# A change to a kernel

A Trainium2 kernel in raw Bass. Each change is traced through the code before it is run; then its result is given, and at the end why.

## The inputs

From the reference program:

~~~python
D_MODEL = 2048
BATCH = 1
SEQ = 256
DEPTH = 1
MIX_WIDTH = D_MODEL
POOL_WIDTH = MIX_WIDTH // 2
POOL_WINDOWS = (2, 4, 8, 16)
POOL_GROUP = POOL_WIDTH // len(POOL_WINDOWS)
FOX_WIDTH = MIX_WIDTH - POOL_WIDTH
FOX_HEADS = 8
FOX_HEAD_DIM = FOX_WIDTH // FOX_HEADS
Q_BLOCK = 128
IN_COLS = POOL_WIDTH + 3 * FOX_WIDTH + FOX_HEADS
N_MEM = 256
XATTN_HEADS = 4
XATTN_HEAD_DIM = D_MODEL // XATTN_HEADS
PEER_HEADS = 8
PEER_KEYS = 128
PEER_EXPERTS = PEER_KEYS * PEER_KEYS
PEER_QUERY_DIM = 256
PEER_HALF = PEER_QUERY_DIM // 2
PEER_TOPK = 16
PEER_TOKEN_CHUNK = 128
EPS = 1e-6
kernel_name = "hymba_pool_fox_peer_layer"
_drawn_inputs = setup_inputs
def setup_inputs(seed: int = 0) -> dict:
    key = jax.random.key(seed)
    ks = jax.random.split(key, 24)
    n = jax.random.normal
    D = D_MODEL
    f32 = jnp.float32
    return {
        "x": n(ks[0], (BATCH, SEQ, D), f32),
        "mem": n(ks[1], (BATCH, N_MEM, D), f32),
        "mix_norm": 1.0 + 0.05 * n(ks[2], (DEPTH, D), f32),
        "w_in": n(ks[3], (DEPTH, D, IN_COLS), f32) * D ** -0.5,
        "b_forget": 3.0 + 0.1 * n(ks[4], (DEPTH, FOX_HEADS), f32),
        "pool_w": n(ks[5], (DEPTH, len(POOL_WINDOWS), POOL_GROUP, POOL_GROUP), f32) * POOL_GROUP ** -0.5,
        "pool_scale": 1.0 + 0.1 * n(ks[6], (DEPTH, POOL_WIDTH), f32),
        "w_out": n(ks[7], (DEPTH, MIX_WIDTH, D), f32) * MIX_WIDTH ** -0.5,
        "xattn_norm": 1.0 + 0.05 * n(ks[8], (DEPTH, D), f32),
        "mem_norm": 1.0 + 0.05 * n(ks[9], (DEPTH, D), f32),
        "xattn_wq": n(ks[10], (DEPTH, D, D), f32) * D ** -0.5,
        "xattn_wk": n(ks[11], (DEPTH, D, D), f32) * D ** -0.5,
        "xattn_wv": n(ks[12], (DEPTH, D, D), f32) * D ** -0.5,
        "xattn_wo": n(ks[13], (DEPTH, D, D), f32) * D ** -0.5,
        "peer_norm": 1.0 + 0.05 * n(ks[14], (DEPTH, D), f32),
        "peer_wq": n(ks[15], (DEPTH, D, PEER_HEADS * PEER_QUERY_DIM), f32) * D ** -0.5,
        "peer_sub_keys": n(ks[16], (DEPTH, PEER_HEADS, 2, PEER_KEYS, PEER_HALF), f32) * PEER_HALF ** -0.5,
        "peer_u": n(ks[17], (DEPTH, PEER_EXPERTS, D), f32) * D ** -0.5,
        "peer_v": n(ks[18], (DEPTH, PEER_EXPERTS, D), f32) * 0.3,
        "final_norm": 1.0 + 0.05 * n(ks[19], (D,), f32),
    }
def setup_inputs(seed=0):
    import zlib
    import numpy as np
    out = dict(_drawn_inputs(seed))
    spreads = {}
    factors = {'b_forget': 24.424, 'xattn_norm': 5.683, 'mem_norm': 4.429, 'peer_norm': 6.705}
    for name, (base, spread) in spreads.items():
        noise = np.random.default_rng([zlib.crc32(name.encode()), seed]).standard_normal(out[name].shape)
        drawn = base * np.exp(spread * noise) if base else spread * noise
        out[name] = __import__('jax').numpy.asarray(drawn.astype(out[name].dtype))
    for name, factor in factors.items():
        out[name] = (out[name] * factor).astype(out[name].dtype)
    return out
~~~

## The kernel

This version passes the check below. Parts that the changes do not touch are left out, as marked.

~~~python
import concourse.bass as bass
from concourse import mybir
from contextlib import ExitStack
class Steps:
    def __init__(self, engine, semaphore, passed=None):
        self.engine, self.semaphore, self.passed, self.n = engine, semaphore, passed, 0
    def __call__(self, instruction, apart=False):
        instruction.then_inc(self.semaphore, 1)
        self.n, self.steps = self.n + 1, self.steps + 1
        self.engine.wait_ge(self.semaphore, self.n)
        if apart:
            self.engine.sem_inc(self.passed, 1)
    steps = 0
    def enter(self, i, per_turn):
        self.start, self.steps, self.per_turn = self.n, 0, per_turn
        self.n = i * per_turn + self.start
    def leave(self, turns):
        assert self.steps == self.per_turn, (self.steps, self.per_turn)
        self.n = self.start + turns * self.per_turn
# ... lines 20 to 23 left out
):
    F32, F32R, BF16, U32 = mybir.dt.float32, mybir.dt.float32r, mybir.dt.bfloat16, mybir.dt.uint32
    ALU, ACT, AX = mybir.AluOpType, mybir.ActivationFunctionType, mybir.AxisListType
    P = 128
    S, D = x.shape[1], x.shape[2]
    TT = S // P
    KT = D // P
    PW = pool_scale.shape[1]
    FH = b_forget.shape[1]
# ... lines 33 to 38 left out
    PH = peer_sub_keys.shape[1]
    KEYS = peer_sub_keys.shape[3]
    TOP = 16
    EPS = 1e-6
    LOW, MASKED = -3.0e38, -1.0e30
    assert TT == 2 and FD == P and XT == 4 and KEYS == P and S == mem.shape[1]
    CW, KC = 512, 2
    CH = KT // KC
# ... lines 47 to 50 left out
    ITEMS = {}
    at = 0
    for name, cols in (("in", PW + 3 * (D - PW)), ("k", D), ("v", D), ("out", D), ("q", D), ("o", D), ("peer", D)):
# ... lines 54 to 57 left out
    GROUPS = TT * PH
    def rows(w):
        return w.rearrange("o (k p) n -> p (o k) n", p=P)
    base = 16512
    KB = 1024
    at_h, at_t1, at_t2 = base, base + 16 * KB, base + 48 * KB
    at_k, at_v, at_f = base + 80 * KB, base + 96 * KB, base + 120 * KB
    at_raw, at_split, at_small = base + 140 * KB, base + 156 * KB, base + 188 * KB
    small = [at_small]
    def put(name, shape, dt, offset=None):
        size = 4 if dt != BF16 else 2
        for n in shape[1:]:
            size *= n
        if offset is None:
            offset, small[0] = small[0], small[0] + (size + 31) // 32 * 32
        return nc.alloc_sbuf_tensor_at(name, shape, dt, offset=offset)
# ... lines 74 to 77 left out
    SLOTS = 3 * RING
# ... lines 79 to 99 left out
    scores = put("scores", [P, TT, PH * 2 * KEYS], F32, at_v)
    skT = put("skT", [P, PH * 2, KEYS], F32, at_v + 16 * KB)
    foxv = put("foxv", [P, TT, FH * P], F32, at_f)
    foxs = put("foxs", [P, FH, 3 * P], F32, at_f + 8 * KB)
    pad = 16
    winA = put("winA", [P, GT, pad + S], F32, at_f + 8 * KB)
    winB = put("winB", [P, GT, pad + S], F32, at_f + 8 * KB + 2304)
    fz, fa, fe, fones = (put(n, [FH, S], F32, at_f + (16 + k) * KB) for k, n in enumerate(("fz", "fa", "fe", "fones")))
    hs = put("hs", [P, 2, TT, CW], F32, at_f)
    qs = put("qs", [P, 2, XT, S], F32, at_f)
    xp = put("xp", [P, XH, TT, S], F32, at_f + 8 * KB)
    xpT = put("xpT", [P, 2, TT, S], F32, at_f)
# ... lines 112 to 119 stand in the diff
    ident = put("ident", [P, P], F32)
    mask = put("mask", [P, 2 * P], F32)
    zeros = put("zeros", [P, CW], BF16)
    junk = put("junk", [P, 2, CW], BF16)
# ... lines 124 to 126 left out
    G_MIX, G_MEM, G_X, G_PEER, G_POOL = 0, KT, 2 * KT, 3 * KT, 4 * KT
    bf = put("bf", [FH, 1], F32)
    warm = put("warm", [P, 1], F32)
# ... lines 130 to 133 left out
    xfac = put("xfac", [P, TT], F32)
    fmax = put("fmax", [P, FH, TT], F32)
    fneg = put("fneg", [P, FH, TT], F32)
# ... lines 137 to 142 stand in the diff
    xrec = put("xrec", [P, 2, TT], F32)
    cur = put("cur", [P, 2, KEYS], F32, at_f + 8 * KB)
    rest = put("rest", [P, 2, KEYS], F32, at_f + 9 * KB)
    top = put("top", [P, 2, TOP], F32)
    top_at = put("top_at", [P, 2, TOP], U32)
    cand = put("cand", [P, TOP, TOP], F32, at_f + 10 * KB)
    cand_rest = put("cand_rest", [P, TOP, TOP], F32, at_f + 11 * KB)
    best = put("best", [P, TOP], F32)
# ... lines 151 to 168 stand in the diff
    w_q_r, w_o_r, w_peer_r = rows(xattn_wq), rows(xattn_wo), rows(peer_wq)
    u_rows, v_rows = peer_u.rearrange("o n d -> (o n) d"), peer_v.rearrange("o n d -> (o n) d")
    with ExitStack() as ctx:
        acc = ctx.enter_context(nc.psum_tensor("acc", [P, 2, 2, CW], F32))
        misc = ctx.enter_context(nc.psum_tensor("misc", [P, 4, CW], F32))
        def sem(name):
            return ctx.enter_context(nc.semaphore(name))
        mem_landed, small_landed, pool_landed, gate_landed = sem("mem_landed"), sem("small_landed"), sem("pool_landed"), sem("gate_landed")
        sk_landed, pgain_landed, fgain_landed, out_landed = sem("sk_landed"), sem("pgain_landed"), sem("fgain_landed"), sem("out_landed")
        x_landed = [sem(f"x_landed{t}") for t in range(TT)]
        raw_landed = [sem(f"raw_landed{s}") for s in range(RING)]
        hi_done, lo_even, lo_odd, chunk_used = sem("hi_done"), sem("lo_even"), sem("lo_odd"), sem("chunk_used")
        acc_free, head_done, head_read = sem("acc_free"), sem("head_done"), sem("head_read")
        peer_landed, peer_used = [sem(f"peer_landed{s}") for s in range(SLOTS)], sem("peer_used")
        consts, gains_T, gains_ready, wf_hi_done, wf_ready = sem("consts"), sem("gains_T"), sem("gains_ready"), sem("wf_hi_done"), sem("wf_ready")
        inv_ready = sem("inv_ready")
        squares, var_ready, root_ready, rstd_ready = sem("squares"), sem("var_ready"), sem("root_ready"), sem("rstd_ready")
        normed_ready = [sem(f"normed_ready{t}") for t in range(TT)]
        tr_ready, tr_hi, tr_lo = sem("tr_ready"), sem("tr_hi"), sem("tr_lo")
        f_done, fa_ready, fl_ready, cum_ready = sem("f_done"), sem("fa_ready"), sem("fl_ready"), sem("cum_ready")
        diff_ready, poolT_done = sem("diff_ready"), sem("poolT_done")
        qk_done, qk_read, fneg_ready, fexp_done, fp_ready = sem("qk_done"), sem("qk_read"), sem("fneg_ready"), sem("fexp_done"), sem("fp_ready")
        pT_done, pT_copied, fo_done, fo_hi, fo_lo = sem("pT_done"), sem("pT_copied"), sem("fo_done"), sem("fo_hi"), sem("fo_lo")
        h_copied = sem("h_copied")
        xs_done, xneg_ready, xexp_done, xp_ready = sem("xs_done"), sem("xneg_ready"), sem("xexp_done"), sem("xp_ready")
        xpT_done, xpT_copied, xo_done, xo_hi, xo_lo = sem("xpT_done"), sem("xpT_copied"), sem("xo_done"), sem("xo_hi"), sem("xo_lo")
# ... lines 195 to 202 stand in the diff
        dve_step, act_step, pool_step, passed = sem("dve_step"), sem("act_step"), sem("pool_step"), sem("passed")
        x_squared, table_ready, zero_ready, v_added, y_scaled = sem("x_squared"), sem("table_ready"), sem("zero_ready"), sem("v_added"), sem("y_scaled")
        block = ctx.enter_context(nc.Block())
        def wait_apart(engine, semaphore, value):
            engine.wait_ge(semaphore, value)
            engine.sem_inc(passed, 1)
        HW = CW // 2
        WKC = KC * CW // HW
        FIRST = ITEMS["peer"][0]
        def head_chunk(slot, kt, col, width):
            at = kt * HW + col
            return slot[:, at // CW, at % CW:at % CW + width]
        def xo_bank(u):
# ... lines 216 to 225 stand in the diff
        def _(sp):
            def item(n, w, i, first=False, chunks=range(CH)):
                for j in chunks:
                    if not (first and j < RING):
                        sp.wait_ge((lo_even, lo_odd)[j % 2], n * HALF + (j // 2 - 1))
                    sp.dma_start(raw[:, j % RING, :, :],
                                 w[:, j * KC:(j + 1) * KC, bass.ts(i, CW)]).then_inc(raw_landed[j % RING], 16)
            for t in range(TT):
                sp.dma_start(h[:, t, :], x[0, t * P:(t + 1) * P, :]).then_inc(x_landed[t], 16)
# ... lines 235 to 251 left out
            for name, w in (("k", w_k_r), ("v", w_v_r), ("out", w_out_r), ("q", w_q_r)):
                n0, items = ITEMS[name]
                with sp.Fori(0, items) as i:
                    item(i + n0, w, i)
            n0, items = ITEMS["o"]
# ... lines 257 to 264 left out
            n0, items = ITEMS["peer"]
            for c in range(PC):
                i, j, u = c // CH, c % CH, c % SLOTS
                if c < RING:
                    sp.wait_ge((lo_even, lo_odd)[u % 2], n0 * HALF + (u // 2 - 1))
                elif c < SLOTS:
                    sp.wait_ge(chunk_used, n0 * CH - HALF + (u % RING + 1))
                else:
                    sp.wait_ge(peer_used, c - SLOTS + 1)
                if i == 0:
                    kt = j % HALF * WKC
                    sp.dma_start(praw[:, u, :, :].rearrange("p k (a c) -> p (k a) c", c=HW),
                                 w_peer_r[:, kt:kt + WKC, j // HALF * HW:(j // HALF + 1) * HW]).then_inc(peer_landed[u], 16)
                else:
# ... lines 279 to 284 stand in the diff
                    cols = slice(half * D // 2, (half + 1) * D // 2)
                    sp.dma_start(out[0, c * P:(c + 1) * P, cols], y_out[:, c, cols]).then_inc(out_landed, 16)
            sp.wait_ge(out_landed, 16 * 2 * TT)
        @block.gpsimd
        def _(pool):
            step = Steps(pool, pool_step)
            step(nc.gpsimd.memset(ident[:, :], 0.0))
            nc.gpsimd.affine_select(out=ident[:, :], in_=ident[:, :], compare_op=ALU.not_equal, fill=1.0,
                                    base=0, pattern=[[-1, P]], channel_multiplier=1).then_inc(consts, 1)
            def low_parts(n, half, chunks=None):
                for j in chunks or range(half * HALF, half * HALF + HALF, 2):
                    pool.wait_ge(hi_done, n * CH + (j + 1))
# ... lines 297 to 301 left out
            nc.gpsimd.affine_select(out=mask[:, P:2 * P], in_=mask[:, P:2 * P], compare_op=ALU.is_ge, fill=MASKED,
                                    base=0, pattern=[[-1, P]], channel_multiplier=1).then_inc(consts, 1)
            step(nc.gpsimd.memset(sel[:, :, :], 0.0))
            nc.gpsimd.affine_select(out=sel[:, :, :], in_=sel[:, :, :], compare_op=ALU.not_equal, fill=1.0,
                                    base=0, pattern=[[-1, FH], [0, P]], channel_multiplier=1).then_inc(consts, 1)
# ... lines 307 to 312 stand in the diff
                                allow_small_or_imprecise_dtypes=True))
            for g in range(len(WINDOWS) - 1, -1, -1):
                step(nc.gpsimd.tensor_scalar(inv[:, g, :], inv[:, 0, :], float(WINDOWS[g]), None, ALU.min))
            pool.sem_inc(inv_ready, 1)
            with pool.Fori(1, ITEMS["peer"][0] - 1) as n:
# ... lines 318 to 368 stand in the diff
                for j in chunks or range(half * HALF, half * HALF + HALF):
                    act.wait_ge(raw_landed[j % RING], n * (2 * 16) + 16 * (j // RING + 1))
                    if not first:
                        act.wait_ge(chunk_used, n * CH + (j - RING + 1))
                    nc.scalar.activation(w_hi[:, j % RING, :, :], raw[:, j % RING, :, :], ACT.Copy).then_inc(hi_done, 1)
            def square_sums(src, i, before, fresh=False):
                for t in range(TT):
                    if not fresh:
                        act.wait_ge(squares, before * TT + (t - 1))
                    nc.scalar.activation(junk[:, t, :], src(t), ACT.Square, accum_out=sq[:, t, bass.ds(i, 1)]).then_inc(squares, 1)
# ... lines 379 to 381 left out
            def pair_hi(pair, bank, hi, kt, gain):
                act.wait_ge(tr_ready, pair + 1)
                for kk in range(2):
                    ins = nc.scalar.activation(hi[:, bass.ds(kt + kk, 1), :], misc[:, bank, kk * S:(kk + 1) * S], ACT.Copy,
                                               scale=gains[:, bass.ds(kt + (gain + kk), 1)])
# ... lines 387 to 432 left out
            for g in range(len(WINDOWS)):
                act.wait_ge(poolT_done, g + 1)
                for dt in range(GT):
                    col = G_POOL + g * GT + dt
                    ins = nc.scalar.activation(t1_hi[:, g * GT + dt, :], misc[:, g, dt * S:(dt + 1) * S], ACT.Copy,
                                               scale=gains[:, col:col + 1])
                ins.then_inc(tr_hi, 1)
            for p in range(PAIRS):
                act.wait_ge(tr_ready, PAIR0["mem"] + p + 1)
                for kk in range(2):
                    ins = nc.scalar.activation(t2_hi[:, 2 * p + kk, :], misc[:, p % 4, kk * S:(kk + 1) * S], ACT.Copy,
                                               scale=gains[:, G_MEM + 2 * p + kk:G_MEM + 2 * p + kk + 1])
# ... lines 445 to 467 left out
            n0, items = ITEMS["v"]
# ... lines 469 to 474 left out
            def residual_items(name, hi, gain, pair0, squares0):
                n0, items = ITEMS[name]
# ... lines 477 to 485 left out
            def x_exps(i):
                q = i % 2
                for t in range(TT):
                    act.wait_ge(xneg_ready, i * TT + t + 1)
                    nc.scalar.activation(xp[:, i, t, :], misc[:, 2 * q + t, 0:S], ACT.Exp, bias=xneg[:, q, t:t + 1],
                                         scale=xfac[:, t:t + 1], accum_out=xsum[:, q, t:t + 1]).then_inc(xexp_done, 1)
            residual_items("out", t2_hi, G_X, PAIR0["h1"], 4)
            n0, items = ITEMS["q"]
# ... lines 494 to 502 left out
            for u in range(2 * XH):
                act.wait_ge(xo_done, u + 1)
                nc.scalar.activation(t1_hi[:, 2 * u:2 * u + 2, :], xo_bank(u).rearrange("p (a s) -> p a s", a=2),
                                     ACT.Copy).then_inc(xo_hi, 1)
            residual_items("o", t2f, G_PEER, PAIR0["h2"], 8)
            n0, items = ITEMS["peer"]
            turn_hi(PAIR0["h2"], ITEMS["o"][1] - 1, t2f, G_PEER)
            root(4)
            def gate_exp(g):
# ... lines 512 to 533 stand in the diff
                    if c or i >= 2:
                        act.wait_ge(y_squared, 4 * c + i - 1)
                    nc.scalar.activation(junk[:, i % 2, :], y_sum[:, c, i * CW:(i + 1) * CW], ACT.Square,
                                         accum_out=sq[:, c, i:i + 1]).then_inc(y_squared, 1)
                act.wait_ge(y_var, c + 1)
                nc.scalar.activation(rt[:, c:c + 1], ss[:, c:c + 1], ACT.Sqrt).then_inc(y_root, 1)
                act.wait_ge(y_rstd, c + 1)
                nc.scalar.activation(y_out[:, c, 0:D // 2], y_out[:, c, 0:D // 2], ACT.Copy, scale=rstd[:, c:c + 1]).then_inc(y_scaled, 1)
            def evacuate_queries(i):
                act.wait_ge(peer_used, i * CH + CH)
# ... lines 544 to 550 left out
            def peer_scores(b):
                at, width = score_batch(b)
# ... lines 553 to 561 left out
            at, width = score_batch(0)
            nc.scalar.activation(scores[:, 1, at:at + width], misc[:, 1, 0:width], ACT.Copy, scale=rstd[:, 1:2]).then_inc(second_scores, 1)
            gate_exp(0)
# ... lines 565 to 568 left out
            gate_exp(1)
            evacuate_queries(2)
            peer_scores(3)
# ... lines 572 to 590 stand in the diff
            step = Steps(dve, dve_step, passed=passed)
            def low_parts(n, half, chunks=None):
                for j in chunks or range(half * HALF + 1, half * HALF + HALF, 2):
                    dve.wait_ge(hi_done, n * CH + (j + 1))
                    nc.vector.tensor_tensor(w_lo[:, j % RING, :, :], raw[:, j % RING, :, :],
                                            w_hi[:, j % RING, :, :].bitcast(F32), ALU.subtract).then_inc(lo_odd, 1)
            def reciprocal_root(k, sums):
                if sums is not None:
                    dve.wait_ge(squares, sums)
                    step(nc.vector.tensor_reduce(ss[:, :], sq[:, :, :], AX.X, ALU.add))
                nc.vector.tensor_scalar(ss[:, :], ss[:, :], 1.0 / D, EPS, ALU.mult, ALU.add).then_inc(var_ready, 1)
# ... lines 602 to 631 left out
            for half in range(2):
                cols = slice(half * D // 2, (half + 1) * D // 2)
# ... lines 634 to 812 left out
            n0, items = ITEMS["q"]
# ... lines 814 to 843 left out
            n0, items = ITEMS["peer"]
# ... lines 845 to 847 left out
            at, width = score_batch(0)
# ... lines 849 to 851 left out
            def top16(rows):
# ... lines 853 to 858 left out
                    nc.vector.max_index(places[:, 0:8], maxima[:, 0:8], values)
                each(lambda values, left, maxima, places: nc.vector.match_replace(left, maxima[:, 0:8], values, LOW), True)
# ... lines 861 to 867 stand in the diff
                                             top[:, 1, :].unsqueeze(1).to_broadcast([P, TOP, TOP]), ALU.add), apart=True)
                top16([(cand[:, :, :].rearrange("p a b -> p (a b)"), cand_rest[:, :, :].rearrange("p a b -> p (a b)"), best, pos)])
                nc.vector.tensor_scalar(neg_best[:, :], best[:, 0:1], -1.0, None, ALU.mult).then_inc(nbest_ready, 1)
                nc.vector.tensor_scalar(ab[:, 0, :], pos[:, :], 4, None, ALU.logical_shift_right)
                step(nc.vector.tensor_scalar(ab[:, 1, :], pos[:, :], TOP - 1, None, ALU.bitwise_and))
                step(nc.vector.tensor_tensor(hot[:, :, :, :].rearrange("p a k i -> p (a k) i"),
                                             ab[:, :, :].rearrange("p a k -> p (a k)").unsqueeze(2).to_broadcast([P, 2 * TOP, TOP]),
# ... lines 875 to 893 stand in the diff
                    if not (first and k == 0):
# ... lines 895 to 924 stand in the diff
                step(nc.vector.tensor_tensor(y_out[:, c, 0:D // 2], y_sum[:, c, 0:D // 2], final_gain[:, 0:D // 2], ALU.mult))
                dve.wait_ge(y_squared, 4 * (c + 1))
                step(nc.vector.tensor_reduce(ss[:, c:c + 1], sq[:, c, :], AX.X, ALU.add))
                nc.vector.tensor_scalar(ss[:, c:c + 1], ss[:, c:c + 1], 1.0 / D, EPS, ALU.mult, ALU.add).then_inc(y_var, 1)
                dve.wait_ge(y_root, c + 1)
                nc.vector.reciprocal(rstd[:, c:c + 1], rt[:, c:c + 1]).then_inc(y_rstd, 1)
# ... lines 931 to 984 stand in the diff
            def chunk_ready(n, j):
                pe.wait_ge((lo_even, lo_odd)[j % 2], n * HALF + (j // 2 + 1))
            def products(n, q, hi, lo, turned, between={}, ready=None):
                pe.wait_ge(acc_free, n + 1)
                for j in range(CH):
# ... lines 990 to 993 left out
                    for kk in range(KC):
                        kt = j * KC + kk
                        first, last = kt == 0, kt == KT - 1
# ... lines 997 to 1051 left out
            for f in range(FH):
                for t in range(TT):
# ... lines 1054 to 1056 left out
                    keys = (t + 1) * P
# ... lines 1058 to 1168 left out
            def p_scores(b, ts=range(TT)):
# ... lines 1170 to 1179 left out
                for t in ts:
                    if b == 0:
                        pe.wait_ge(head_read, t + 1)
                    for c in cs:
                        at = (c - cs[0]) * KEYS
# ... lines 1185 to 1196 left out
            n0, items = ITEMS["peer"]
# ... lines 1198 to 1217 left out
            def query_item(i, between):
# ... lines 1219 to 1223 left out
                for j in range(CH):
                    c = i * CH + j
                    pe.wait_ge(peer_landed[c % SLOTS], 16 * (c // SLOTS + 1))
                    for kk in range(KC):
                        kt = j * KC + kk
                        for ct in range(CT):
                            ins = nc.tensor.matmul(acc[:, q, ct // 2, ct % 2 * S:(ct % 2 + 1) * S], praw[:, c % SLOTS, kk, ct * P:(ct + 1) * P],
                                                   t2f[:, kt, :], start=kt == 0 and ct % 2 == 0, stop=kt == KT - 1 and ct % 2 == 1,
                                                   skip_group_check=True)
                    ins.then_inc(peer_used, 1)
                    if j == between:
                        p_scores(i)
            query_item(1, 0)
            query_item(2, HALF - 1)
# ... lines 1238 to 1265 stand in the diff
def kernel(**inputs):
    import numpy as _np
# ... lines 1268 to 1282 left out
~~~

## The check

Each version is built for the chip and then run in the instruction-level simulator with its race detector on. The run must end, and the outputs must be finite and agree with the reference within bounds. A version can fail by a data race, a semaphore race, a deadlock, NaN or inf, wrong values, a read of memory that it has not written, or a refusal by the build. The simulator fills memory that was never written with NaN and refuses most reads of bytes that still belong to an earlier tile.

## Change 1, to the kernel above

~~~diff
--- before.py
+++ after.py
@@ -112,8 +112,20 @@
     skraw = put("skraw", [P, PH * 2, P], F32, at_f + 8 * KB)
     pq = put("pq", [P, 2, CT, S], F32, at_f)
     u_ring = put("u_ring", [P, 4, D], F32, at_t1)
-    v_ring = put("v_ring", [P, 4, D], F32, at_split)
-    final_gain = put("final_gain", [P, D], F32, at_raw)
+    DENSE = 40
+    FROM = KEYS - DENSE
+    WB = 8
+    BATCHES = P // WB
+    HS = TOP * PH
+    v_parts = (put("v_low", [P, 2, D], F32, at_t2 + 16 * KB), put("v_high", [P, 2, D], F32, at_split + 16 * KB),
+               put("v_more", [P, 2, D], F32, at_k))
+    VS = 4
+    V2S = 6
+    wT = (put("wT0", [P, DENSE, P], F32, at_raw), put("wT1", [P, DENSE, P], F32, at_v))
+    final_gain = put("final_gain", [P, D], F32, at_raw + 20 * KB)
+    hotB = put("hotB", [P, 2, WB, DENSE], F32, at_raw + 28 * KB)
+    listsT = put("listsT", [P, 3, P], F32, at_raw + 28 * KB + 2560)
+    hotA = put("hotA", [P, 2, WB, P], F32, at_f)
     product = put("product", [P, D], BF16, at_f + 16 * KB)
     y_sum = put("y_sum", [P, TT, D], F32, at_t2)
     y_out = put("y_out", [P, TT, D], F32, at_t2 + 16 * KB)
@@ -137,6 +149,7 @@
     fsum = put("fsum", [P, FH, TT], F32)
     frec = put("frec", [P, FH, TT], F32)
     pT = put("pT", [P, 2, 3 * P], F32)
+    lists = put("lists", [P, 3, TT, HS], F32, small[0] - 3 * KB)
     xmax = put("xmax", [P, 2, TT], F32)
     xneg = put("xneg", [P, 2, TT], F32)
     xsum = put("xsum", [P, 2, TT], F32)
@@ -151,18 +164,17 @@
     pos = put("pos", [P, TOP], U32)
     ab = put("ab", [P, 2, TOP], U32)
     hot = put("hot", [P, 2, TOP, TOP], F32, at_f + 12 * KB)
-    picked = put("picked", [P, 2, TOP], F32)
     iota = put("iota", [P, TOP], F32)
     neg_best = put("neg_best", [P, 1], F32)
     exps = put("exps", [P, TOP], F32)
     exp_sum = put("exp_sum", [P, 1], F32)
     exp_rec = put("exp_rec", [P, 1], F32)
     gate = put("gate", [P, 2, TOP], F32)
-    idx_u = put("idx_u", [P, 2, TOP], U32)
-    idx_v = put("idx_v", [P, 2, TOP], U32)
+    idx = put("idx", [P, GROUPS, TOP], U32)
+    low_wts = put("low_wts", [P, GROUPS, TOP], F32)
+    keys = put("keys", [P, KEYS], F32)
     dots = put("dots", [P, 2, TOP], F32)
     acts = put("acts", [P, 2, TOP], F32)
-    wts = put("wts", [P, 2, TOP], F32)
     diag = put("diag", [P, 4, P], F32, at_f + 14 * KB)
     assert small[0] <= 229344, small[0]
     w_in_r, w_k_r, w_v_r, w_out_r = rows(w_in), rows(xattn_wk), rows(xattn_wv), rows(w_out)
@@ -195,8 +207,11 @@
         skT_done, skT_copied, ps_done = sem("skT_done"), sem("skT_copied"), sem("ps_done")
         first_scores, second_scores, scores_ready = sem("first_scores"), sem("second_scores"), sem("scores_ready")
         u_landed = [sem(f"u_landed{s}") for s in range(4)]
-        v_landed = [sem(f"v_landed{s}") for s in range(4)]
-        routed, idx_v_ready, nbest_ready, gexp_done = sem("routed"), sem("idx_v_ready"), sem("nbest_ready"), sem("gexp_done")
+        v_landed = [sem(f"v_landed{s}") for s in range(VS)]
+        late_landed = [sem(f"late_landed{s}") for s in range(V2S)]
+        tile_landed = [sem(f"tile_landed{s}") for s in range(4)]
+        routed, nbest_ready, gexp_done = sem("routed"), sem("nbest_ready"), sem("gexp_done")
+        lists_done, hot_ready, wT_done, wT_copied, tile_used = sem("lists_done"), sem("hot_ready"), sem("wT_done"), sem("wT_copied"), sem("tile_used")
         dot_done, gelu_done, wts_ready, diag_ready, v_used = sem("dot_done"), sem("gelu_done"), sem("wts_ready"), sem("diag_ready"), sem("v_used")
         y_gained, y_rstd = sem("y_gained"), sem("y_rstd")
         y_done, y_added, y_squared, y_var, y_root, y_ready = sem("y_done"), sem("y_added"), sem("y_squared"), sem("y_var"), sem("y_root"), sem("y_ready")
@@ -216,10 +231,15 @@
             return acc[:, 1, u % 2, :] if u % 4 < 2 else misc[:, u % 4, :]
         PAIRS = KT // 2
         PAIR0 = {"x": 0, "mem": PAIRS, "h1": 2 * PAIRS, "h2": 3 * PAIRS}
-        BY_DVE = [2, 5, 8, 11, 12, 13, 14, 15]
-        BY_PE = [k for k in range(TOP) if k not in BY_DVE]
         PC = CH * ITEMS["peer"][1]
         AHEAD = 12
+        TILE0 = PH * TOP
+        def v_slot(i):
+            return v_parts[i // 2][:, i % 2, :]
+        def v_share(p):
+            if p < 2:
+                return range(0)
+            return range(8 * (p - 2), 8 * (p - 1)) if p < PH else range(48 + 10 * (p - PH), 58 + 10 * (p - PH))
         def score_batch(b):
             return (b * HW, HW) if b < 2 else ((b - 1) * CW, CW)
         @block.sync
@@ -279,6 +299,12 @@
                     sp.dma_start(praw[:, u, :, :], w_peer_r[:, j * KC:(j + 1) * KC, i * CW:(i + 1) * CW]).then_inc(peer_landed[u], 16)
             sp.wait_ge(scores_ready, items)
             sp.dma_start(final_gain[:, :], final_norm.rearrange("(o d) -> o d", o=1).to_broadcast([P, D])).then_inc(fgain_landed, 16)
+            for t in range(DENSE):
+                if t < 4:
+                    sp.wait_ge(dot_done, GROUPS * TOP - 4 + t + 1)
+                else:
+                    sp.wait_ge(tile_used, t - 3)
+                sp.dma_start(u_ring[:, t % 4, :], v_rows[(FROM + t) * KEYS:(FROM + t + 1) * KEYS, :]).then_inc(tile_landed[t % 4], 16)
             for c in range(TT):
                 for half in range(2):
                     sp.wait_ge((y_scaled, y_ready)[half], c + 1)
@@ -307,6 +333,8 @@
             low_parts(1, 0)
             nc.gpsimd.memset(zeros[:, :], 0.0).then_inc(consts, 1)
             nc.gpsimd.memset(fones[:, :], 1.0).then_inc(consts, 1)
+            nc.gpsimd.iota(keys[:, :], pattern=[[1, KEYS]], base=0, channel_multiplier=0,
+                           allow_small_or_imprecise_dtypes=True)
             nc.gpsimd.iota(iota[:, :], pattern=[[1, TOP]], base=0, channel_multiplier=0,
                            allow_small_or_imprecise_dtypes=True).then_inc(consts, 1)
             step(nc.gpsimd.iota(inv[:, 0, :], pattern=[[1, S]], base=1, channel_multiplier=0,
@@ -318,51 +346,41 @@
                 low_parts(n, 1)
                 low_parts(n + 1, 0)
             low_parts(ITEMS["peer"][0] - 1, 1)
-            def gather_u(p, q, k, fresh=False):
-                if not (fresh and k < 4):
-                    wait_apart(pool, dot_done, p * TOP + (k - 3))
+            def gather_u(p, k):
+                n = p * TOP + k
+                if n >= 4:
+                    pool.wait_ge(dot_done, n - 3)
                 nc.gpsimd.indirect_dma_start(
                     out=u_ring[:, k % 4, :], out_offset=None, in_=u_rows,
-                    in_offset=bass.IndirectOffsetOnAxis(ap=idx_u[:, q, k:k + 1], axis=0)).then_inc(u_landed[k % 4], 16)
-            def gather_v(g, q, k, fresh=False):
-                if not (fresh and k < 4):
-                    wait_apart(pool, v_used, g * TOP + (k - 3))
+                    in_offset=bass.IndirectOffsetOnAxis(ap=idx[:, p, k:k + 1], axis=0)).then_inc(u_landed[k % 4], 16)
+            def gather_v(n, slot, landed):
                 nc.gpsimd.indirect_dma_start(
-                    out=v_ring[:, k % 4, :], out_offset=None, in_=v_rows,
-                    in_offset=bass.IndirectOffsetOnAxis(ap=idx_v[:, q, k:k + 1], axis=0)).then_inc(v_landed[k % 4], 16)
-            def period(p, q):
-                pool.wait_ge(routed, p + 1)
-                pool.wait_ge(idx_v_ready, p)
-                for k in range(TOP):
-                    gather_u(p, q, k)
-                    gather_v(p - 1, 1 - q, k)
+                    out=v_slot(slot), out_offset=None, in_=v_rows,
+                    in_offset=bass.IndirectOffsetOnAxis(ap=idx[:, n // TOP, n % TOP:n % TOP + 1], axis=0),
+                    bounds_check=FROM * KEYS - 1, oob_is_err=False).then_inc(landed, 16)
             pool.wait_ge(routed, 1)
             pool.wait_ge(chunk_used, ITEMS["peer"][0] * CH)
             for k in range(TOP):
-                gather_u(0, 0, k, fresh=True)
-            pool.wait_ge(routed, 2)
-            for k in range(AHEAD):
-                gather_u(1, 1, k)
-            pool.wait_ge(idx_v_ready, 1)
-            pool.wait_ge(peer_used, PC)
-            for k in range(TOP):
-                gather_v(0, 0, k, fresh=True)
-                if k + AHEAD < TOP:
-                    gather_u(1, 1, k + AHEAD)
-            with pool.Fori(1, GROUPS // 2) as b:
-                period(b * 2, 0)
-                period(b * 2 + 1, 1)
-            pool.wait_ge(idx_v_ready, GROUPS)
-            for k in range(TOP):
-                if k - 4 in BY_DVE:
-                    pool.wait_ge(v_added, BY_DVE.index(k - 4) + 1)
-                elif k >= 4:
-                    pool.wait_ge(v_used, (GROUPS - 1) * TOP + BY_PE.index(k - 4) + 1)
+                gather_u(0, k)
+            for p in range(1, GROUPS):
+                pool.wait_ge(routed, p + 1)
+                share = v_share(p)
+                for k in range(TOP):
+                    gather_u(p, k)
+                    for n in share[k * len(share) // TOP:(k + 1) * len(share) // TOP]:
+                        if n >= VS:
+                            pool.wait_ge(v_used, n - VS + 1)
+                        elif n == 2:
+                            pool.wait_ge(peer_used, PC - CH)
+                        gather_v(n, n % VS, v_landed[n % VS])
+            for m in range(TILE0):
+                if m >= V2S:
+                    pool.wait_ge(v_added, m - V2S + 1)
+                elif m < VS:
+                    pool.wait_ge(v_used, TILE0 - VS + m + 1)
                 else:
-                    pool.wait_ge(v_used, (GROUPS - 1) * TOP + k - 3)
-                nc.gpsimd.indirect_dma_start(
-                    out=v_ring[:, k % 4, :], out_offset=None, in_=v_rows,
-                    in_offset=bass.IndirectOffsetOnAxis(ap=idx_v[:, 1, k:k + 1], axis=0)).then_inc(v_landed[k % 4], 16)
+                    pool.wait_ge(dot_done, GROUPS * TOP)
+                gather_v(TILE0 + m, m % V2S, late_landed[m % V2S])
         @block.scalar
         def _(act):
             def high_parts(n, half, first=False, chunks=None):
@@ -512,22 +530,34 @@
                 act.wait_ge(nbest_ready, g + 1)
                 nc.scalar.activation(exps[:, :], best[:, :], ACT.Exp, bias=neg_best[:, 0:1],
                                      accum_out=exp_sum[:, 0:1]).then_inc(gexp_done, 1)
-            def diagonals(g, q, ks=range(TOP), fresh=False):
-                act.wait_ge(wts_ready, g + 1)
-                for k in ks:
-                    if not fresh:
-                        act.wait_ge(v_used, g * TOP + (k - 3))
-                    nc.scalar.activation(diag[:, k % 4, :], ident[:, :], ACT.Copy, scale=wts[:, q, k:k + 1]).then_inc(diag_ready, 1)
+            def diagonals(ns):
+                for n in ns:
+                    act.wait_ge(wts_ready, n // TOP + 1)
+                    if n >= 4:
+                        act.wait_ge(v_used, n - 3)
+                    nc.scalar.activation(diag[:, n % 4, :], ident[:, :], ACT.Copy,
+                                         scale=low_wts[:, n // TOP, n % TOP:n % TOP + 1]).then_inc(diag_ready, 1)
+            def weights_T(b):
+                c, t = b // BATCHES, b % BATCHES * WB
+                act.wait_ge(wT_done, b + 1)
+                nc.scalar.activation(wT[c][:, :, t:t + WB], acc[:, 0, b % 2, 0:WB * DENSE].rearrange("p (t x) -> p x t", x=DENSE),
+                                     ACT.Copy).then_inc(wT_copied, 1)
             def gelu(g, q, c):
                 act.wait_ge(dot_done, g * TOP + TOP)
                 nc.scalar.activation(acts[:, q, :], dots[:, q, :], ACT.Gelu, scale=rstd[:, c:c + 1]).then_inc(gelu_done, 1)
-            def period(p, q, c, second=False, last=False):
-                if second:
-                    diagonals(p - 1, 1 - q, range(4), fresh=True)
-                if not last:
+            def period(p):
+                if p + 1 < GROUPS:
                     gate_exp(p + 1)
-                diagonals(p - 1, 1 - q, range(4 if second else 0, TOP))
-                gelu(p, q, c)
+                share = v_share(p)
+                diagonals(share[:4])
+                if p >= PH:
+                    weights_T(2 * (p - PH))
+                    diagonals(share[4:7])
+                    weights_T(2 * (p - PH) + 1)
+                    diagonals(share[7:])
+                else:
+                    diagonals(share[4:])
+                gelu(p, p % 2, p // PH)
             def finish(c):
                 for i in range(4):
                     act.wait_ge(y_added, 4 * c + i + 1)
@@ -572,19 +602,14 @@
             gelu(0, 0, 0)
             evacuate_queries(items - 1)
             peer_scores(items)
-            period(1, 1, 0, second=True)
-            for c in range(TT):
-                with act.Fori(c * PH // 2 + 1 - c, (c + 1) * PH // 2 - c) as b:
-                    period(b * 2, 0, c)
-                    period(b * 2 + 1, 1, c)
+            gate_exp(2)
+            gelu(1, 1, 0)
+            for p in range(2, GROUPS):
+                period(p)
+            nc.scalar.activation(warm[:, :], zeros[:, 0:1], ACT.Sqrt).then_inc(table_ready, 1)
+            for b in range(BATCHES, 2 * BATCHES):
+                weights_T(b)
             finish(0)
-            period(GROUPS - 2, 0, 1)
-            period(GROUPS - 1, 1, 1, last=True)
-            nc.scalar.activation(warm[:, :], zeros[:, 0:1], ACT.Sqrt).then_inc(table_ready, 1)
-            act.wait_ge(wts_ready, GROUPS)
-            for m, k in enumerate(BY_PE):
-                act.wait_ge(v_used, (GROUPS - 1) * TOP + m - 3)
-                nc.scalar.activation(diag[:, m % 4, :], ident[:, :], ACT.Copy, scale=wts[:, 1, k:k + 1]).then_inc(diag_ready, 1)
             finish(1)
         @block.vector
         def _(dve):
@@ -861,7 +886,7 @@
                 each(lambda values, left, maxima, places: nc.vector.max(maxima[:, 8:16], left), True)
                 each(lambda values, left, maxima, places: nc.vector.max_index(places[:, 8:16], maxima[:, 8:16], left), True)
             def route(g, q, c, head):
-                step(nc.vector.tensor_copy(cur[:, :, :], scores[:, c, bass.ds(head * (2 * KEYS), 2 * KEYS)].rearrange("p (a k) -> p a k", a=2)),
+                step(nc.vector.tensor_copy(cur[:, :, :], scores[:, c, head * (2 * KEYS):(head + 1) * (2 * KEYS)].rearrange("p (a k) -> p a k", a=2)),
                      apart=True)
                 top16([(cur[:, a, :], rest[:, a, :], top[:, a, :], top_at[:, a, :]) for a in range(2)])
                 step(nc.vector.tensor_tensor(cand[:, :, :], top[:, 0, :].unsqueeze(2).to_broadcast([P, TOP, TOP]),
@@ -875,19 +900,33 @@
                                              iota[:, :].unsqueeze(1).to_broadcast([P, 2 * TOP, TOP]), ALU.is_equal))
                 step(nc.vector.tensor_tensor(hot[:, :, :, :], hot[:, :, :, :],
                                              top_at[:, :, :].unsqueeze(2).to_broadcast([P, 2, TOP, TOP]), ALU.mult))
-                step(nc.vector.tensor_reduce(picked[:, :, :], hot[:, :, :, :], AX.X, ALU.add))
-                nc.vector.scalar_tensor_tensor(idx_u[:, q, :], picked[:, 0, :], float(KEYS), picked[:, 1, :],
+                at = slice(g % PH * TOP, (g % PH + 1) * TOP)
+                step(nc.vector.tensor_reduce(lists[:, 0:2, c, at], hot[:, :, :, :], AX.X, ALU.add))
+                nc.vector.scalar_tensor_tensor(idx[:, g, :], lists[:, 0, c, at], float(KEYS), lists[:, 1, c, at],
                                                ALU.mult, ALU.add).then_inc(routed, 1)
             def gates(g, q):
                 dve.wait_ge(gexp_done, g + 1)
                 step(nc.vector.reciprocal(exp_rec[:, :], exp_sum[:, :]))
                 step(nc.vector.tensor_scalar(gate[:, q, :], exps[:, :], exp_rec[:, 0:1], None, ALU.mult))
-            ROUTE_STEPS = 1 + 4 + 1 + 4 + 4 + 2
-            def weights(g, q, fresh=False):
+            def weights(g):
+                c, at = g // PH, slice(g % PH * TOP, (g % PH + 1) * TOP)
                 dve.wait_ge(gelu_done, g + 1)
-                if not fresh:
-                    dve.wait_ge(diag_ready, g * TOP - (TOP - 1))
-                nc.vector.tensor_tensor(wts[:, q, :], acts[:, q, :], gate[:, q, :], ALU.mult).then_inc(wts_ready, 1)
+                step(nc.vector.tensor_tensor(lists[:, 2, c, at], acts[:, g % 2, :], gate[:, g % 2, :], ALU.mult))
+                nc.vector.scalar_tensor_tensor(low_wts[:, g, :], lists[:, 0, c, at], float(FROM), lists[:, 2, c, at],
+                                               ALU.is_lt, ALU.mult).then_inc(wts_ready, 1)
+            def take_lists(c):
+                dve.wait_ge(lists_done, c + 1)
+                step(nc.vector.tensor_copy(listsT[:, :, :].rearrange("p a t -> p (a t)"), acc[:, 1, 0, 0:3 * P]))
+            def one_hots(b):
+                t, q = b % BATCHES * WB, b % 2
+                if b >= 2:
+                    dve.wait_ge(wT_done, b - 1)
+                nc.vector.tensor_tensor(hotA[:, q, :, :], listsT[:, 1, t:t + WB].unsqueeze(2).to_broadcast([P, WB, KEYS]),
+                                        keys[:, :].unsqueeze(1).to_broadcast([P, WB, KEYS]), ALU.is_equal)
+                step(nc.vector.tensor_tensor(hotB[:, q, :, :], listsT[:, 0, t:t + WB].unsqueeze(2).to_broadcast([P, WB, DENSE]),
+                                             keys[:, FROM:].unsqueeze(1).to_broadcast([P, WB, DENSE]), ALU.is_equal))
+                nc.vector.tensor_tensor(hotB[:, q, :, :], hotB[:, q, :, :], listsT[:, 2, t:t + WB].unsqueeze(2).to_broadcast([P, WB, DENSE]),
+                                        ALU.mult).then_inc(hot_ready, 1)
             def dot_products(g, q, c, ks, first=False):
                 for k in ks:
                     dve.wait_ge(u_landed[k % 4], g * (16 * TOP // 4) + 16 * (k // 4 + 1))
@@ -895,30 +934,38 @@
                         dve.wait_ge(dot_done, g * TOP + k)
                     nc.vector.tensor_tensor_reduce(out=product[:, :], in0=u_ring[:, k % 4, :], in1=hn[:, c, :], scale=1.0, scalar=0.0,
                                                    op0=ALU.mult, op1=ALU.add, accum_out=dots[:, q, k:k + 1]).then_inc(dot_done, 1)
-            def period(g, q, c, next_c, next_head, last=False):
-                for s in range(4):
-                    dve.wait_ge(v_landed[s], g * (16 * TOP // 4) - 16 * TOP // 4)
-                dve.wait_ge(routed, g + 1)
-                nc.vector.tensor_copy(idx_v[:, q, :], idx_u[:, q, :]).then_inc(idx_v_ready, 1)
-                weights(g - 1, 1 - q)
-                dve.wait_ge(wts_ready, g)
-                if not last:
-                    route(g + 1, 1 - q, next_c, next_head)
+            def period(g):
+                q, c = g % 2, g // PH
+                weights(g - 1)
+                if g + 1 < GROUPS:
+                    if g + 1 < PH:
+                        dve.wait_ge(scores_ready, (g + 1) // 2 + 1)
+                    route(g + 1, 1 - q, (g + 1) // PH, (g + 1) % PH)
                     gates(g + 1, 1 - q)
-                dot_products(g, q, c, range(0, TOP))
+                if g < PH:
+                    dot_products(g, q, c, range(0, TOP))
+                else:
+                    dot_products(g, q, c, range(0, 6))
+                    if g == PH:
+                        take_lists(0)
+                    one_hots(2 * (g - PH))
+                    dot_products(g, q, c, range(6, 12))
+                    one_hots(2 * (g - PH) + 1)
+                    dot_products(g, q, c, range(12, TOP))
+            def add_values(m):
+                dve.wait_ge(late_landed[m % V2S], 16 * (m // V2S + 1))
+                if m:
+                    dve.wait_ge(v_added, m)
+                nc.vector.scalar_tensor_tensor(y_sum[:, 1, :], v_slot(m % V2S), low_wts[:, PH + m // TOP, m % TOP:m % TOP + 1],
+                                               (y_sum if m else h)[:, 1, :], ALU.mult, ALU.add).then_inc(v_added, 1)
             def finish(c):
-                k = TOP - 1
-                if c == 0:
-                    dve.wait_ge(y_done, 1)
-                else:
-                    dve.wait_ge(v_landed[k % 4], GROUPS * (16 * TOP // 4))
+                dve.wait_ge(y_done, c + 1)
                 for i in range(4):
                     cols = slice(i * CW, (i + 1) * CW)
                     if c == 0:
                         ins = nc.vector.tensor_tensor(y_sum[:, c, cols], misc[:, i, :], h[:, c, cols], ALU.add)
                     else:
-                        ins = nc.vector.scalar_tensor_tensor(y_sum[:, c, cols], v_ring[:, k % 4, cols], wts[:, 1, k:k + 1],
-                                                             y_sum[:, c, cols], ALU.mult, ALU.add)
+                        ins = nc.vector.tensor_tensor(y_sum[:, c, cols], acc[:, i // 2, i % 2, :], y_sum[:, c, cols], ALU.add)
                     ins.then_inc(y_added, 1)
                 dve.wait_ge(fgain_landed, 16)
                 dve.wait_ge(y_added, 4 * c + 4)
@@ -931,54 +978,33 @@
                 dve.wait_ge(y_rstd, c + 1)
                 nc.vector.scalar_tensor_tensor(y_out[:, c, D // 2:D], y_sum[:, c, D // 2:D], rstd[:, c:c + 1], final_gain[:, D // 2:D],
                                                ALU.mult, ALU.mult).then_inc(y_ready, 1)
-            def two_periods(b, c, next_c, last=False):
-                head = b * 2 - c * PH
-                period(b * 2, 0, c, c, head + 1)
-                period(b * 2 + 1, 1, c, next_c, (head + 2) if next_c == c else 0, last=last)
             route(0, 0, 0, 0)
-            dve.wait_ge(routed, 1)
-            nc.vector.tensor_copy(idx_v[:, 0, :], idx_u[:, 0, :]).then_inc(idx_v_ready, 1)
             dot_products(0, 0, 0, range(0, 4), first=True)
             gates(0, 0)
             dot_products(0, 0, 0, range(4, 8))
             dve.wait_ge(scores_ready, 1)
             route(1, 1, 0, 1)
-            dve.wait_ge(routed, 2)
-            nc.vector.tensor_copy(idx_v[:, 1, :], idx_u[:, 1, :]).then_inc(idx_v_ready, 1)
             dot_products(0, 0, 0, range(8, TOP))
             gates(1, 1)
             dot_products(1, 1, 0, range(0, 8))
-            weights(0, 0, fresh=True)
-            dve.wait_ge(wts_ready, 1)
+            weights(0)
             dot_products(1, 1, 0, range(8, AHEAD))
             dve.wait_ge(scores_ready, 2)
             route(2, 0, 0, 2)
             gates(2, 0)
             dot_products(1, 1, 0, range(AHEAD, TOP))
-            dve.wait_ge(scores_ready, items)
-            HB = PH // 2
-            with dve.Fori(0, HB - 2) as i:
-                step.enter(i, 2 * ROUTE_STEPS)
-                two_periods(i + 1, 0, 0)
-            step.leave(HB - 2)
-            two_periods(HB - 1, 0, 1)
-            with dve.Fori(0, HB - 1) as i:
-                step.enter(i, 2 * ROUTE_STEPS)
-                two_periods(i + HB, 1, 1)
-            step.leave(HB - 1)
+            for g in range(2, GROUPS):
+                period(g)
+            weights(GROUPS - 1)
+            take_lists(1)
+            for b in range(BATCHES):
+                one_hots(BATCHES + b)
+                if b % 2:
+                    add_values(b // 2)
+            for m in range(BATCHES // 2, TILE0):
+                add_values(m)
+            dve.wait_ge(v_added, TILE0)
             finish(0)
-            two_periods(2 * HB - 1, 1, 1, last=True)
-            weights(GROUPS - 1, 1)
-            dve.wait_ge(wts_ready, GROUPS)
-            for m, k in enumerate(BY_DVE[:-1]):
-                dve.wait_ge(v_landed[k % 4], (GROUPS - 1) * (16 * TOP // 4) + 16 * (k // 4 + 1))
-                nc.vector.scalar_tensor_tensor(y_sum[:, 1, :], v_ring[:, k % 4, :], wts[:, 1, k:k + 1], (y_sum if m else h)[:, 1, :],
-                                               ALU.mult, ALU.add).then_inc(v_added, 1)
-                dve.wait_ge(v_added, m + 1)
-                if k == TOP - 5:
-                    dve.wait_ge(y_done, TT)
-                    step(nc.vector.tensor_tensor(y_sum[:, 1, :], acc[:, :, :, :].rearrange("p a b n -> p (a b n)"),
-                                                 y_sum[:, 1, :], ALU.add))
             finish(1)
         @block.tensor
         def _(pe):
@@ -1238,28 +1264,62 @@
             query_item(3, HALF - 1)
             p_scores(4)
             pe.wait_ge(scores_ready, items)
-            for c in range(TT):
-                banks = [misc[:, n, :] for n in range(4)] if c == 0 else [acc[:, n // 2, n % 2, :] for n in range(4)]
-                for o in banks:
-                    nc.tensor.matmul(o, zeros[:, 0:P], zeros[:, :], start=True, stop=False)
-                with pe.Fori(c * PH, (c + 1) * PH - c) as g:
-                    for k in range(TOP):
-                        pe.wait_ge(v_landed[k % 4], g * (16 * TOP // 4) + 16 * (k // 4 + 1))
-                        pe.wait_ge(diag_ready, g * TOP + (k + 1))
-                        for n, o in enumerate(banks):
-                            ins = nc.tensor.matmul(o, diag[:, k % 4, :], v_ring[:, k % 4, n * CW:(n + 1) * CW], start=False, stop=False)
-                        ins.then_inc(v_used, 1)
-                if c == TT - 1:
-                    g = GROUPS - 1
-                    for m, k in enumerate(BY_PE):
-                        pe.wait_ge(v_landed[k % 4], g * (16 * TOP // 4) + 16 * (k // 4 + 1))
-                        pe.wait_ge(diag_ready, g * TOP + m + 1)
-                        for n, o in enumerate(banks):
-                            ins = nc.tensor.matmul(o, diag[:, m % 4, :], v_ring[:, k % 4, n * CW:(n + 1) * CW], start=False, stop=False)
-                        ins.then_inc(v_used, 1)
-                for o in banks:
-                    ins = nc.tensor.matmul(o, zeros[:, 0:P], zeros[:, :], start=False, stop=True)
-                ins.then_inc(y_done, 1)
+            low = [misc[:, n, :] for n in range(4)]
+            high = [acc[:, n // 2, n % 2, :] for n in range(4)]
+            def take_values(n):
+                pe.wait_ge(v_landed[n % VS], 16 * (n // VS + 1))
+                pe.wait_ge(diag_ready, n + 1)
+                for i, o in enumerate(low):
+                    ins = nc.tensor.matmul(o, diag[:, n % 4, :], v_slot(n % VS)[:, i * CW:(i + 1) * CW], start=False, stop=False)
+                ins.then_inc(v_used, 1)
+            def turn_lists(c):
+                pe.wait_ge(wts_ready, (c + 1) * PH)
+                for a in range(3):
+                    ins = nc.tensor.transpose(acc[:, 1, 0, a * P:(a + 1) * P], lists[:, a, c, :], ident[:, :])
+                ins.then_inc(lists_done, 1)
+            def scatter_weights(b):
+                pe.wait_ge(hot_ready, b + 1)
+                if b >= 2:
+                    pe.wait_ge(wT_copied, b - 1)
+                for t in range(WB):
+                    ins = nc.tensor.matmul(acc[:, 0, b % 2, t * DENSE:(t + 1) * DENSE], hotA[:, b % 2, t, :], hotB[:, b % 2, t, :],
+                                           start=True, stop=True)
+                ins.then_inc(wT_done, 1)
+            def dense_tile(t, c):
+                for i, o in enumerate((low, high)[c]):
+                    ins = nc.tensor.matmul(o, wT[c][:, t, :], u_ring[:, t % 4, i * CW:(i + 1) * CW], start=c == 1 and t == 0, stop=t == DENSE - 1)
+                return ins
+            for o in low:
+                nc.tensor.matmul(o, zeros[:, 0:P], zeros[:, :], start=True, stop=False)
+            for p in range(2, GROUPS):
+                share = v_share(p)
+                if p == PH:
+                    turn_lists(0)
+                for n in share[:4]:
+                    take_values(n)
+                if p >= PH:
+                    scatter_weights(2 * (p - PH))
+                    for n in share[4:7]:
+                        take_values(n)
+                    scatter_weights(2 * (p - PH) + 1)
+                    for n in share[7:]:
+                        take_values(n)
+                else:
+                    for n in share[4:]:
+                        take_values(n)
+            turn_lists(1)
+            for b in range(BATCHES, 2 * BATCHES):
+                scatter_weights(b)
+            pe.wait_ge(wT_copied, 2 * BATCHES)
+            for t in range(DENSE):
+                pe.wait_ge(tile_landed[t % 4], 16 * (t // 4 + 1))
+                ins = dense_tile(t, 0)
+                if t < DENSE - 4:
+                    dense_tile(t, 1).then_inc(tile_used, 1)
+            ins.then_inc(y_done, 1)
+            for t in range(DENSE - 4, DENSE):
+                ins = dense_tile(t, 1)
+            ins.then_inc(y_done, 1)
 _INS = ['x', 'mem', 'mix_norm', 'w_in', 'b_forget', 'pool_w', 'pool_scale', 'w_out', 'xattn_norm', 'mem_norm', 'xattn_wq',
         'xattn_wk', 'xattn_wv', 'xattn_wo', 'peer_norm', 'peer_wq', 'peer_sub_keys', 'peer_u', 'peer_v', 'final_norm']
 _OUTS = [((1, 256, 2048), 'float32')]
~~~

### Trace

1. Hunks in order.
 - SBUF map: `v_parts`, `wT`, `hotA`, `hotB`, `listsT`; `final_gain` moved to `at_raw + 20 * KB`.
 - `lists` placed over the last 3 KiB before `small[0]`.
 - `picked`, `idx_u`, `idx_v`, `wts` dropped; `idx`, `low_wts`, `keys` added.
 - Semaphores: `late_landed`, `tile_landed`, `lists_done`, `hot_ready`, `wT_done`, `wT_copied`, `tile_used`; `idx_v_ready` dropped.
 - Helpers `v_slot`, `v_share`.
 - SP: 40 dense tiles into `u_ring`.
 - Pool: `keys` iota, gathers unrolled, `bounds_check` on v.
 - ACT: `diagonals`, `weights_T`, unrolled periods.
 - DVE: `lists`, `low_wts`, `one_hots`, `add_values`, new `finish`.
 - PE: `take_values`, `turn_lists`, `scatter_weights`, `dense_tile`.

2. SBUF map in KiB from `base`.
 - t2 is 48-80, k 80-96, v 96-120, f 120-140, raw 140-156, split 156-188.
 - `wT0` is 40*128*4 = 20 KiB, 140-160. `final_gain` is 160-168. `hotB` is 2560 B from 168, `listsT` 1536 B after it, ending at 172 exactly, where `v_high` (172-188) begins.
 - `v_low` is 64-80, the bytes of `y_out`. `v_more` is 80-96. `wT1` is 96-116, over `scores` and part of `skT`. `hotA` is 120-128, below `cur` at 128.
 - `lists` is 3*2*128*4 = 3072 B, exactly the size of `pT`, which was put just before it. `pT` belongs to the fox stage, which precedes every route.
 - Small growth is 2560 - 512 = 2048 B. Several small lines are left out, so the total cannot be formed.

3. Can `v_high` be overwritten while `praw` is still read? A slot is 4 KiB and RING is 4, so SLOTS = 12 and `v_high` is slots 8-11. PC = 32; chunks 24-31 use slots 0-7, and the last users of 8-11 are chunks 20-23. `pool.wait_ge(peer_used, PC - CH)` is 24, exactly those. `hotB` sits in slot 7 and `wT0` in 0-4; both are first written at period 8, after `route(7)` waited for `scores_ready` 4, hence after all queries. SP's `final_gain` waits for `scores_ready` too.

4. `v_low` entries 0 and 1 are gathered at p = 2 with only `routed` 3. The query matmuls then still read `t2f`; its placement is in lines left out. It is [P, 16, 256] at 4 bytes, 16 KiB, half of t2; the printed lines do not say which half. `hn` is also unplaced, but entry m = 4, the first in `v_more`, waits for `dot_done` 256, after which no dot product reads `hn`. This point stays partly unseen.

5. Late slots. m = 0..3 wait for `v_used` 125+m; entry 124+m sits in slot m, so the count is exact. m = 6 waits for `v_added` 1, m = 127 for 122 (entry 121, slot 1, and 127 % 6 = 1). `late_landed[m % 6]` expects 16*(m//6+1), one DMA in flight per slot, as the Trainium skill asks for a shared DMA semaphore.

6. Skipped rows: `bounds_check=FROM * KEYS - 1` is 11263, the last index of row 87. A skipped partition keeps old slot bytes, multiplied by zero in `low_wts`. Could those be NaN? `v_high` held weight chunks on all slots, t2 and k held activations in earlier stages, so the product is zero if those bytes are finite; the exact older tensors are left out. `is_lt` against 88.0 on exact small integers splits the same way as 11263, and the dense part covers rows 88-127, so each expert counts once.

7. Dense part. `turn_lists` makes [slot, token]; each token's matmul gives [second key, row], summed over 128 slots, 8*40 = 320 columns of one bank. Every matmul has `start=True` in a shared bank: the skill says that clears bits, not data, and nothing accumulates there. `weights_T` reads [p, x, t] into `wT[c][:, :, t:t + WB]`, both 40 by 8. Tile t's rows (88+t)*128.. put the second key on partitions, matching `wT[c][:, t, :]`.

8. PSUM traffic. `scatter_weights(b)` writes acc bank b%2, reuse after `wT_copied` b-1. DVE reads acc[:, 1, 0] in a waited step; `turn_lists(1)` follows `wts_ready` 16, later than that step. `high` starts in all acc banks only after `wT_copied` 32, which implies `take_lists(1)`. `low` in misc begins after `scores_ready`, and is opened by zero matmuls. `finish(0)` reads misc after the last `dense_tile(39, 0)` while PE works in acc: different banks.

9. Tiles. t = 0..3 wait for `dot_done` 253..256, the last users of u slots 0..3. t = 4 waits for `tile_used` 1, t = 39 for 36; PE increments it for t = 0..35, after both halves, 36 in all. The last four tiles stay in the ring for the second pass.

10. Deadlock in period 8? Share is 48..57. PE needs entries 48-51 before scatter 0; pool issues entry 51 at k = 6 (7*10//16 = 4), and `gather_u(8, 6)` needs three dots, while DVE does six without PE. `take_lists(0)` needs `wts_ready` 8, issued at the start of the period. DVE's hots 0 and 1 wait for nothing; entry 54 comes at k = 11, needing eight dots, which follow hot 0. Entry 54 also needs `v_used` 51, entry 50, taken before scatter 0. ACT's order matches PE's. At p = 15 the share is 118..127 of group 7, weights long ready, and hots 14 and 15 wait for `wT_done` 13 and 14. In the tail, hot b waits for `wT_done` b-1, PE for `wT_copied` b-1, and ACT runs all before `finish(0)`. No cycle.

11. Same-engine hazards on DVE. `low_wts` of group 15 has no direct wait, but `take_lists(1)` waits for `lists_done` 2, which PE raises after `wts_ready` 16; `add_values` is thus ordered. `hotB` is reread after a `step`. `hotA` has no increment of its own; the VectorE queue is strict FIFO, and the skill's DRAIN holds a following instruction until the pipe empties, with the intervening waited step before `hot_ready`. `keys` is written ahead of an incremented iota and two further waited pool steps leading to `inv_ready`; each Q7 core runs its share in order.

12. Reuse. `acts`, `gate` and `exps` keep their orders: `weights(g)` waits on its first op, and `gates(g)` is stepped before the next route. `rstd` is overwritten in `finish(0)` only after all gelus. `y_out` over `v_low` is written only after `dve.wait_ge(v_added, TILE0)`, and all `v_used` precede that. `wT1` over `scores` follows `route(15)`. Unrolled `Steps` count on without `enter`.

13. Operands: gathers use U32 indices in SBUF, pool touches no PSUM, transposes are F32 to F32, matmuls pair F32 with F32 at 512 columns or fewer. No illegal one appears.

14. No fault was found. The riskiest new access is the early gather into `v_high` and `v_low` beside live queries; `pool.wait_ge(peer_used, PC - CH)` closes the first, and the placement of `t2f` is unseen for the second. Remaining doubt lies there and in the small-area total. The forecast is a pass.

Verdict before the run: it passes the check (chance of passing: 82 in 100).

### Result

The version passed the check. It also gave the right result on a Trainium2 chip.

## Why change 1 passed

A near version deadlocked:

~~~text
DeadlockException: Deadlock detected!
simulate(): machine quiescent with 7 timeline(s) still parked — deadlock:
  Core 0: PL waits for DVE, DVE waits for PE, PE waits for PL.
  The program has branches, so an instruction said to be still to come may never run.
  Core 0: PL is stuck at I-1599 (RegisterMove, just before kernel.py:353): dot_done (Sem207) is 128 and must be >= 129. DVE I-13758 (ISA, kernel.py:935) would add 1, but comes 3 instructions after I-6067, where DVE is stuck; 127 more instructions would add to it.
[cut]
~~~

From that version to this one:

~~~diff
--- before.py
+++ after.py
@@ -946,7 +946,7 @@
                     dot_products(g, q, c, range(0, TOP))
                 else:
+                    dot_products(g, q, c, range(0, 6))
                     if g == PH:
                         take_lists(0)
-                    dot_products(g, q, c, range(0, 6))
                     one_hots(2 * (g - PH))
                     dot_products(g, q, c, range(6, 12))
@@ -1294,9 +1294,9 @@
             for p in range(2, GROUPS):
                 share = v_share(p)
+                if p == PH:
+                    turn_lists(0)
                 for n in share[:4]:
                     take_values(n)
                 if p >= PH:
-                    if p == PH:
-                        turn_lists(0)
                     scatter_weights(2 * (p - PH))
                     for n in share[4:7]:
~~~

The easiest place to break is period 8, where Pool, DVE and PE first wait on each other. PE needs values 48 to 51 for `share[:4]`. Pool issues 48 at k = 1, 49 at k = 3, 50 at k = 4 and 51 at k = 6, each after `gather_u(8, k)`, which waits for `dot_done` 125 + k. Pool thus needs dots of period 8 from k = 4 on.

Here PE runs `turn_lists(0)` before those values. It needs only `wts_ready` 8, which `weights(7)` gives at the start of DVE's period. DVE also does `dot_products(g, q, c, range(0, 6))` before `take_lists(0)`.

In the near version DVE waited in `take_lists(0)` with no dot of period 8 done, and PE took values 48 to 51 before turning the lists. The message fits: `dot_done` is 128 and must be 129, the wait of `gather_u(8, 4)`, so value 50 was never issued. I-6067 is likely DVE's wait on `lists_done`. The ring is PL, DVE, PE.

By count either move alone breaks it: `turn_lists(0)` first needs no value, and six dots give 134, enough for value 51 (131). Neither was run alone. The rule, that in-order queues must not wait in a ring, comes from the code and the message.

The trace in hindsight. The forecast was right. Step 10 decided it: it walked period 8 and used the six dots, though it never said that `turn_lists(0)` precedes `share[:4]`.

Step 11's "two further waited pool steps" is wrong: the `inv` iota and the `WINDOWS` loop make five, if `WINDOWS` has the four entries of `POOL_WINDOWS`. Its use of the DRAIN is wrong too: that is a gap between starts, not a fence that makes data visible. `hotA` rests on the in-order queue and the waited `hotB` step before `hot_ready`. Step 13's "matmuls pair F32 with F32" is wrong for the opening `zeros` matmuls, which pair BF16 with BF16.

Steps 2, 4 and 6 rested on left-out lines: the space total, where `t2f` lies, and whether stale slot bytes are finite. The pass settles the space total and shows, for the simulated run, that the early gather met no race and that no stale byte made the output wrong; the chip run gave the right result too.

To carry over. When a change unrolls loops into interleaved work on several in-order engines, walk the first period where a new handshake appears. For each wait, follow what the work it needs is queued behind, and check that this does not lead, through the other engines' waits, back to work queued behind this wait.
